# A change to a kernel

A Trainium2 kernel in raw Bass. Each change is traced through the code before it is run; then its result is given, and at the end why.

## The inputs

From the reference program:

~~~python
D_MODEL = 1024
BATCH = 1
SEQ = 256
DEPTH = 2
CHUNK = 64
N_A_LAYERS = DEPTH // 2
N_B_LAYERS = DEPTH - N_A_LAYERS
A_HEADS = 8
A_HEAD_K = 128
A_HEAD_V = 128
A_QK_WIDTH = A_HEADS * A_HEAD_K
A_V_WIDTH = A_HEADS * A_HEAD_V
A_CONV = 4
A_CONV_WIDTH = 2 * A_QK_WIDTH + A_V_WIDTH
A_IN_WIDTH = 2 * A_QK_WIDTH + 2 * A_V_WIDTH + 2 * A_HEADS
B_HEADS = 16
B_HEAD_DIM = 64
B_WIDTH = B_HEADS * B_HEAD_DIM
LEFT_CHUNKS = 8
BAND = (LEFT_CHUNKS + 1) * CHUNK
REL_CLIP = 256
FFN_DIM = 2816
FFN_CONV = 3
EPS = 1e-6
NEG_INF = -1e30
DEPTH_2 = 1
CTX_LEN = 256
GRID_W = 64
RET_HEADS = 4
RET_DK = 128
RET_DV = 128
RET_CHUNK = 128
RET_W = RET_HEADS * RET_DV
RET_SCALE = RET_DK ** -0.5
ATT_HEADS = 8
ATT_KV_HEADS = 2
ATT_GROUP = ATT_HEADS // ATT_KV_HEADS
ATT_HD = 64
ATT_W = ATT_HEADS * ATT_HD
ATT_SCALE = ATT_HD ** -0.5
Q_BLOCK = 128
MIX_W = RET_W + ATT_W
D_FF = 4 * D_MODEL
ROPE_BASE = 10000.0
RQ_OFF = 0
RK_OFF = RQ_OFF + RET_HEADS * RET_DK
RG_OFF = RV_OFF + RET_W
def setup_inputs(seed=0):
    out = dict(first_inputs(seed))
    for name, value in second_inputs(seed + 1).items():
        if name != "x":
            out[name + "_2"] = value
    return out
def setup_inputs(seed=0):
    import zlib
    import numpy as np
    out = dict(_drawn_inputs(seed))
    spreads = {}
    factors = {'a_out_norm': 4.377,
     'kv_norm': 8.0,
     'b_norm': 8.0,
     'b_rel_bias': 4.945,
     'f_norm': 2.922,
     'f_conv_b': 5.925,
     'final_norm': 2.784,
     'norm1_g_2': 8.0,
     'norm2_g_2': 8.0,
     'ret_gn_g_2': 8.0,
     'q_norm_g_2': 8.0,
     'k_norm_g_2': 8.0,
     'final_norm_g_2': 2.738}
    for name, (base, spread) in spreads.items():
        noise = np.random.default_rng([zlib.crc32(name.encode()), seed]).standard_normal(out[name].shape)
        drawn = base * np.exp(spread * noise) if base else spread * noise
        out[name] = jnp.asarray(drawn.astype(out[name].dtype))
    for name, factor in factors.items():
        out[name] = (out[name] * factor).astype(out[name].dtype)
    return out
~~~

## The kernel

This version passes the check below. Parts that the changes do not touch are left out, as marked.

~~~python
from contextlib import ExitStack, contextmanager
import numpy as np
import concourse.bass as bass
from concourse import mybir
F32 = mybir.dt.float32
F32R = mybir.dt.float32r
ALU = mybir.AluOpType
ACT = mybir.ActivationFunctionType
AX = mybir.AxisListType.X
P = 128
SEQ = 256
TT = SEQ // P
D = 1024
KD = D // P
# ... lines 15 to 23 left out
RET_H = 4
ATT_H, ATT_KV, ATT_D = 8, 2, 64
FF2_TILES = 4 * D // P
# ... lines 27 to 48 left out
MOD_RING = 3
# ... lines 50 to 79 left out
for _name in ("qkv", "wo_a", "up0", "wo_b", "up1", "wo_c", "ff1"):
    STAGED[_name] = _s
    _s += BLOCKS[_name][1]
STAT = {n: i for i, n in enumerate(("a", "f0", "kv", "f1", "ctx", "x2", "n1", "n2", "fin"))}
TURN = {n: i for i, n in enumerate(("a", "f0", "kv", "f1", "ctx", "n1", "n2"))}
SCALED = {n: i for i, n in enumerate(("a", "f0", "kv", "q", "f1", "ctx", "n1", "n2"))}
GAINED = {n: i for i, n in enumerate(("a", "f0", "kv", "q", "f1"))}
SHIFTED = {n: i for i, n in enumerate(("ctx", "n1", "n2"))}
READY = {}
_c = 0
for _name in SCALED:
    READY[_name] = _c
    _c += 4
NORMED = {n: i for i, n in enumerate(("a", "ctx", "n1", "n2"))}
TAPS = {"up0": 0, "up1": 44}
DOWN_TURN_BANKS = (4, 6, 5, 7)
RES = {"down0": 4, "down1": 8, "x2": 10, "ff2": 14, "fin": 16}
PRODS = {"down0": 0, "down1": 22}
ACTS = {"down0": 0, "down1": 22, "ff2": 44}
AUX = 4
TOK_HEAD = [(16, 0), (20, 0), (8, 0), (12, 0), (16, 1), (20, 1)]
TOK_BANK = (4, 5, 6, 7, 6, 7)
DECAYS = (2, 3, 0, 1)
RET_BANKS = (0, 3, 0, 3)
RET_OUT = (2, 2, 2, 1)
ATT_PAIR = ((4, 5), (6, 7))
BAND_Y = 4
BAND_PAIRS = B_HEADS // 2
ATT_Y = BAND_Y + BAND_PAIRS
RET_Y = ATT_Y + ATT_H
class Steps:
    def __init__(self, eng, sem):
        self.eng, self.sem, self.n, self.base = eng, sem, 0, 0
    def put(self, ins):
        ins.then_inc(self.sem, 1)
        self.n += 1
        return self.n
    def wait(self, n):
        self.eng.wait_ge(self.sem, self.base + n)
    def do(self, ins):
        self.wait(self.put(ins))
    @contextmanager
    def loop(self, i, turns, each):
        first = self.n
        self.base = i * each
        yield
        assert self.n - first == each, (self.n - first, each)
        self.base = 0
        self.n = first + turns * each
def turns(eng, count, body, steps=None, each=0, between=None, before_last=None):
    head = count % 4 or 4
    for j in range(head):
        body(0, j)
    if between:
        between()
    n = (count - head) // 4
    tail = 4 if n == 1 or before_last else 0
    n -= tail // 4
    if n > 0:
        with eng.Fori(0, n) as i:
            if steps is None:
                for j in range(4):
                    body(i, head + j)
            else:
                with steps.loop(i, n, 4 * each):
                    for j in range(4):
                        body(i, head + j)
    for j in range(count - tail, count) if count > head else ():
        if before_last and j == count - 1:
            before_last()
        body(0, j)
def one(m):
    return bass.ds(m, 1)
def build(nc, a, out):
    with ExitStack() as ctx:
        def sb(name, shape, dt=F32, where=ctx):
            return where.enter_context(nc.sbuf_tensor(name, shape, dt))
        def sem(name):
            return ctx.enter_context(nc.semaphore(name))
        raw = sb("raw", [P, RAW, 1024])
# ... lines 160 to 165 stand in the diff
        cst = sb("cst", [P, N_CONSTS])
        rows_a = sb("rows_a", [P, 152])
        stage = sb("stage", [P, 2, 2, SEQ])
        cv = sb("cv", [P, 2, 2, SEQ])
        gate1 = sb("gate1", [P, D])
        gate2 = sb("gate2", [P, D])
        modc = sb("modc", [P, MOD_TILES, 2])
        gate_cols = sb("gate_cols", [P, 2, KD])
        gs1 = sb("gs1", [P, KD, 2])
        gs2 = sb("gs2", [P, KD])
        ssq = sb("ssq", [P, TT])
        ssq_part = sb("ssq_part", [P, TT])
        msq = sb("msq", [P, TT])
        rstd = sb("rstd", [P, TT])
        sqp = sb("sqp", [P, TT, 4])
        rd = sb("rd", [P, TT, SEQ])
        rdiag, rcol = rd[:, 0], rd[:, 1]
        sqf = sb("sqf", [P, TT, 2])
        q4 = sb("q4", [P, 2, TT])
# ... lines 185 to 215 stand in the diff
        hf, = place(16, ("hf", [P, TT, D]))
        zL, = place(0, ("zL", [P, KD, SEQ], F32R))
        zH = yH
        with ExitStack() as s:
            sb("pad_m", [P, 2 * TT * D], where=s)
            baw = sb("baw", [P, KD, 16], where=s)
            baH = sb("baH", [P, KD, 16], F32R, where=s)
            baL = sb("baL", [P, KD, 16], F32R, where=s)
        with ExitStack() as s:
            tok = sb("tok", [P, TT, QKV_TILES, HK], where=s)
            feat = sb("feat", [P, QKV_TILES, SEQ], where=s)
            T_ = sb("T_", [P, 16, P], where=s)
            MT = sb("MT", [P, 16, P], where=s)
            U_ = sb("U_", [P, 16, P], where=s)
            AT = sb("AT", [P, 16, P], where=s)
            zs = sb("zs", [P, TT, D], where=s)
            sm = sb("sm", [P, 24, 24], where=s)
            r32 = sb("r32", [P, 3, 32], where=s)
            modw = sb("modw", [P, MOD_RING, D], where=s)
            b8 = sb("b8", [P, 3, 16, 8], where=s)
        a8, t8, d8 = b8[:, 0], b8[:, 1], b8[:, 2]
        sel = stage[:].rearrange("p a b n -> p (a b n)")[:, 0:7 * P].rearrange("p (k n) -> p k n", k=7)
# ... lines 238 to 244 stand in the diff
            aL = sb("aL", [P, SPLIT, SEQ], F32R, where=s)
            rows_f = sb("rows_f", [P, D], where=s)
        with ExitStack() as s:
            p_b = sb("p_b", [P, 2, 4, 384], where=s)
            pT_b = sb("pT_b", [P, 2, 4, 384], where=s)
# ... lines 250 to 255 stand in the diff
            st_b = sb("st_b", [P, 2, 3, 8], where=s)
        ps = [ctx.enter_context(nc.psum_tensor(f"ps{b}", [P, 512], F32)) for b in range(8)]
        x_in = sem("x_in")
        consts_in = sem("consts_in")
        slab_in = sem("slab_in")
        slab_masked = sem("slab_masked")
        early_in = sem("early_in")
        late_in = sem("late_in")
        final_in = sem("final_in")
        unit_in = [sem(f"unit_in{i}") for i in range(RAW)]
        hi_done = sem("hi_done")
        lo_done = sem("lo_done")
        unit_done = sem("unit_done")
        bank_free = sem("bank_free")
        unstaged = sem("unstaged")
        silu_done = sem("silu_done")
        prod_done = sem("prod_done")
        a_hi = sem("a_hi")
        a_lo = sem("a_lo")
        sq_done = sem("sq_done")
        ms_done = sem("ms_done")
        rstd_done = sem("rstd_done")
        xn_done = sem("xn_done")
        turned = sem("turned")
        val_dve = sem("val_dve")
        x_bank = sem("x_bank")
        r_dve = sem("r_dve")
        r_pe = sem("r_pe")
        r_done = sem("r_done")
        tap_done = sem("tap_done")
        half_done = sem("half_done")
        hf_done = sem("hf_done")
        win_done = sem("win_done")
        x_hi = sem("x_hi")
        x_ready = sem("x_ready")
        res_done = sem("res_done")
        act_s = sem("act_s")
        dve_s = sem("dve_s")
        pool_s = sem("pool_s")
        c_ready = sem("c_ready")
        ba_done = sem("ba_done")
        ba_rows = sem("ba_rows")
        cond_ready = sem("cond_ready")
        cond_in = sem("cond_in")
        mod_in = [sem(f"mod_in{i}") for i in range(MOD_RING)]
        mod_used = sem("mod_used")
        gate_dve = sem("gate_dve")
        gate_out = sem("gate_out")
        gate_in = sem("gate_in")
        out_done = sem("out_done")
        g_act = sem("g_act")
        g_dve = sem("g_dve")
        g_sum = sem("g_sum")
        tok_pe = sem("tok_pe")
        tok_act = sem("tok_act")
        q_sq = sem("q_sq")
        q_ss = sem("q_ss")
        q_eps = sem("q_eps")
        sel_pool = sem("sel_pool")
        a8_pool = sem("a8_pool")
        a8_dve = sem("a8_dve")
        sel_pe = sem("sel_pe")
        arg_dve = sem("arg_dve")
        up_exp = sem("up_exp")
        k_scale = sem("k_scale")
        dg_pool = sem("dg_pool")
        diff_dve = sem("diff_dve")
        arg_pool = sem("arg_pool")
        row_pe = sem("row_pe")
        exp_act = sem("exp_act")
        kq_pe = sem("kq_pe")
        m_dve = sem("m_dve")
        at_dve = sem("at_dve")
        mt_pe = sem("mt_pe")
        mt_act = sem("mt_act")
        kk_pe = sem("kk_pe")
        u_pe = sem("u_pe")
        u_act = sem("u_act")
        dbl_pe = sem("dbl_pe")
        dbl_dve = sem("dbl_dve")
# ... lines 336 to 389 left out
        gate_hbm = nc.dram_tensor("gate_rows", (2, D), F32, kind="Internal").ap()
        def mod_tile(m):
            return (modw if m < MOD_LATE else modw2)[:, m % MOD_RING]
# ... lines 393 to 399 left out
        def _(sp):
# ... lines 401 to 407 left out
            def feature_major(name, w, at):
                wk = w.rearrange("(k p) n -> p k n", p=P)
                def body(i, j):
                    for f in range(2):
                        unit(i, 8, U(name) + 2 * j + f, wk[:, :, bass.ds(at(i * 4 + j, f), P)], KD)
# ... lines 413 to 420 left out
            def win_units():
                wk = a["w_in_2"][0].rearrange("(k p) n -> p k n", p=P)
                c = U("win")
                for o, n in WIN:
                    kk = 1024 // n
                    for k in range(0, KD, kk):
# ... lines 427 to 438 left out
            token_major("z", a["a_w_in"][0], 3 * D)
# ... lines 440 to 444 left out
            token_major("v", a["w_kv"], D)
# ... lines 446 to 457 left out
        def _(pe):
# ... lines 459 to 476 left out
            def feature_major(name, x, between=None, n=None):
                def body(i, j):
# ... lines 479 to 481 left out
                    for f in range(2):
                        w = [y.rearrange("p (k n) -> p k n", k=KD) for y in w_unit(i, 8, U(name) + 2 * j + f)]
                        for k in range(KD):
                            if n and isinstance(i, int) and j == 0 and f == 0 and k % 2 == 0:
                                pe.wait_ge(x_ready, READY[n] + k // 2 + 1)
                            last = three(b[:, f * SEQ:(f + 1) * SEQ], [y[:, k] for y in w],
                                         [y[:, k] for y in x], k == 0, k == KD - 1)
# ... lines 489 to 546 left out
            def turn_rows(n, rows=xn):
                for t in range(TT):
                    pe.wait_ge(xn_done, 2 * NORMED[n] + t + 1)
                    for k in range(KD):
# ... lines 551 to 741 left out
            def win_pe(X, C):
# ... lines 743 to 763 left out
                def states():
                    pe.wait_ge(m_ck, 4)
                    pe.wait_ge(bank_free, bw + 12)
                    for d in range(2):
                        for n in range(RET_H):
# ... lines 769 to 793 left out
                def att_scores(i):
# ... lines 795 to 799 left out
                    for t in range(TT):
                        mm(ps[ATT_PAIR[s][t]][:], aqT[64 * s:64 * s + 64, j, t * P:(t + 1) * P],
# ... lines 802 to 820 left out
                def ret_scores(x):
# ... lines 822 to 824 left out
                    for j in range(TT):
                        last = mm(ps[RET_BANKS[x]][:, j * SEQ:(j + 1) * SEQ], rkT[:, n, j * P:(j + 1) * P], rqT[:, n],
                                  start=True, stop=True)
                    last.then_inc(m_s, 1)
                def ret_outputs(x):
# ... lines 830 to 837 left out
                    for d, o in enumerate((b[:, 256:512], ps[RET_BANKS[x]][:, 0:256])):
                        for t in range(TT):
                            last = mm(o[:, t * P:(t + 1) * P], rqT[:, n, t * P:(t + 1) * P], s_fb[:, d, n], start=True, stop=True)
                    last.then_inc(m_o, 1)
                def ret_turn(part):
                    pe.wait_ge(y_rows, part + 1)
                    pe.wait_ge(m_od, 3 + part)
                    for f in range(2):
                        for t in range(TT):
                            o = f * SEQ + t * P
                            tr = nc.tensor.transpose(ps[2 + part][:, o:o + P], o_r[:, t, DECAYS[2 * part + f]], ident)
# ... lines 849 to 925 left out
            X, Y = [xH, xL], [yH, yL]
            X, Y = [xH, xL], [yH, yL]
# ... lines 928 to 931 left out
            for k in range(KD):
                last = three(ps[AUX][0:16, 0:SEQ], [baH[:, k], baL[:, k]], [y[:, k] for y in X], k == 0, k == KD - 1)
# ... lines 934 to 953 left out
            feature_major("up1", Y, n="f1", between=lambda: turn_rows("ctx", ctx_in))
            ready("ctx")
            down("down1", F_TILES)
            win_pe(X, [xcH, xcL])
            pe.wait_ge(m_od, RET_H)
# ... lines 959 to 963 left out
        def _(act):
# ... lines 965 to 990 left out
            def added(name, n, gain, after=None):
# ... lines 992 to 998 left out
                for j in range(4):
                    if j >= 2:
                        turned_pair(n, n, j - 2, AUX + j - 2, gain, yH)
# ... lines 1002 to 1008 left out
                    if j == 3:
                        for b in (2, 3):
                            turned_pair(n, n, b, AUX + b, gain, yH)
# ... lines 1012 to 1215 left out
            def win_act():
# ... lines 1217 to 1228 left out
                def decay(x):
# ... lines 1230 to 1233 left out
                    for d, name in enumerate(("fwd", "bwd")):
                        o, n = TABLES[name][0], DECAYS[x]
                        last = fn(wt[:, d], tb[:, o:o + 512], ACT.Exp, scale=lg[:, 4 * d + n:4 * d + n + 1])
# ... lines 1237 to 1254 left out
                def ret_stats(part, step):
# ... lines 1256 to 1259 left out
                    for x in (2 * part, 2 * part + 1):
                        for t in range(TT):
                            o, c, n = o_r[:, t, DECAYS[x]], slice(2 * x + t, 2 * x + t + 1), 2 * x + t
# ... lines 1263 to 1279 left out
                for k in range(4):
                    for t in range(TT):
                        o = TABLES["pos"][0] + 2 * k + t
                        last = fn(dec[:, k, t], lg[:, 4 * (k % 2):4 * (k % 2) + 4], ACT.Exp, scale=tb[:, o:o + 1])
# ... lines 1284 to 1301 left out
                for b in range(2):
                    act.wait_ge(q_turn, b + 1)
                    cp(aqT[:, 2 * b:2 * b + 2].rearrange("p a b -> p (a b)"), ps[4 + b][:]).then_inc(q_tact, 1)
# ... lines 1305 to 1317 left out
                for d in range(2):
                    act.wait_ge(m_state, d + 1)
                    cp(s_fb[:, d].rearrange("p a b -> p (a b)"), ps[1 + d][:], scale=HK ** -0.5).then_inc(m_sact, 1)
# ... lines 1321 to 1329 left out
                ret_turned(1, 1, rkT)
# ... lines 1331 to 1340 left out
                ret_turned(3, 0, rqT)
# ... lines 1342 to 1373 left out
            act.dma_start(baw[:], a["a_w_in"][0].rearrange("(k p) n -> p k n", p=P)[:, :, 4 * D:4 * D + 16]).then_inc(early_in, 16)
# ... lines 1375 to 1393 left out
            def ffn(l):
                up, down_ = f"up{l}", f"down{l}"
                if l == 1:
                    act.wait_ge(late_in, 64)
                    squares("ctx", ctx_in, xvc[:].rearrange("p (t k) n -> p t (k n)", t=TT))
# ... lines 1399 to 1416 left out
                turns(act, BLOCKS[up][1], body, before_last=first_tiles(down_), between=None if l == 0 else lambda: scaled(
                    "ctx", "ctx", lambda k: gs1[:, k, 1:2], lambda k: modc[:, k, 1:2], xcH, xvc))
# ... lines 1419 to 1443 left out
            def two_norms(c):
                for src, mark, base, o, junk in ((h, res_done, RES["down1"] - 4, sqp, xn[:]),
                                                 (hf, hf_done, 0, sqf, xv[:].rearrange("p (t k) n -> p t (k n)", t=TT))):
                    for t in range(TT):
                        act.wait_ge(mark, base + 2 * c + t + 1)
                        q = fn(junk[:, t, c * 512:(c + 1) * 512], src[:, t, c * 512:(c + 1) * 512], ACT.Square, scale=D ** -0.5,
# ... lines 1450 to 1464 left out
        def _(pool):
# ... lines 1466 to 1474 left out
            def mod_fetch(products, tiles=MOD_LATE):
                while fetched[0] < tiles and (fetched[0] < MOD_RING or mod_before(fetched[0] - MOD_RING + 1) <= products):
                    m = fetched[0]
                    fetched[0] += 1
                    if m >= MOD_RING:
                        pool.wait_ge(mod_used, mod_before(m - MOD_RING + 1))
                    pool.dma_start(mod_tile(m), a["w_mod_t"][m * P:(m + 1) * P, :]).then_inc(mod_in[m % MOD_RING], 16)
# ... lines 1482 to 1546 left out
            pool.dma_start(row_f1[:], a["rows_c"][:, 0:1024].partition_broadcast(P).rearrange("p a n -> p (a n)")).then_inc(late_in, 16)
            pool.dma_start(ctx_in[:], a["ctx_2"].rearrange("o (t p) d -> p (o t) d", p=P)).then_inc(late_in, 16)
            pool.dma_start(tb[:], a["tables"]).then_inc(late_in, 16)
            pool.dma_start(rows_c[:], a["rows_c"][:, 1024:1664].partition_broadcast(P).rearrange("p a n -> p (a n)")).then_inc(late_in, 16)
# ... lines 1551 to 1568 left out
            for t in range(TT):
                last = ptt(sg[:, t], sg[:, t], rows_c[:, 0:512], ALU.mult)
# ... lines 1571 to 1574 left out
            pool.wait_ge(m_o, RET_H)
# ... lines 1576 to 1579 left out
            pool.dma_start(rows_f[:], a["rows_c"][:, 1664:2688].partition_broadcast(P).rearrange("p a n -> p (a n)")).then_inc(final_in, 16)
            norm("fin")
        @block.vector
        def _(dve):
# ... lines 1584 to 1603 left out
            def mod_sums(n):
                for _ in range(n):
                    m, v = mod_at.pop(0)
                    if v == mod_products(m) - 1:
                        dve.wait_ge(mod_in[m % MOD_RING], 16 * (m // MOD_RING + 1))
# ... lines 1609 to 1625 left out
            def normed(n, src, o=None):
# ... lines 1627 to 1629 left out
                ts(msq[:], ssq[:], 1.0 / D, EPS, ALU.mult, ALU.add).then_inc(ms_done, 1)
# ... lines 1631 to 1663 left out
            def down(name, count, gate=None):
# ... lines 1665 to 1681 left out
                for c in range(2):
# ... lines 1683 to 1696 left out
                    if name == "down1":
                        for t in range(TT):
                            cc = slice(c * 512, (c + 1) * 512)
                            dve.wait_ge(res_done, RES[name] - 4 + 2 * c + t + 1)
                            tt(hf[:, t, cc], h[:, t, cc], row_f1[:, cc], ALU.mult).then_inc(hf_done, 1)
# ... lines 1702 to 1714 left out
            def added(name, n, gain, after=None):
                for j in range(4):
                    if j >= 2:
                        turned_pair(n, j - 2, AUX + j - 2, gain, yH, yL)
# ... lines 1719 to 1723 left out
                    else:
                        for b in (2, 3):
                            turned_pair(n, b, AUX + b, gain, yH, yL)
# ... lines 1727 to 1732 left out
            def mean_square(n, parts):
                dve.wait_ge(sq_done, 2 * STAT[n] + 2)
                st.do(nc.vector.tensor_reduce(ssq_part[:], sqp[:, :, 0:parts], AX, ALU.add))
                ts(msq[:], ssq_part[:], 1.0 / D, EPS, ALU.mult, ALU.add).then_inc(ms_done, 1)
# ... lines 1737 to 1966 left out
            def win_dve():
# ... lines 1968 to 1982 left out
                def query_squares(t):
                    x, _ = heads(t)
# ... lines 1985 to 1995 left out
                def key_rows(t):
                    x, xc = heads(t)
                    kn = rows_c[:, 576:640]
# ... lines 1999 to 2006 left out
                def query_rows(t):
                    x, _ = heads(t)
                    dve.wait_ge(pw_out, 5 + t)
                    st.do(tt(x[:, 0:8], x[:, 0:8], bc(st_a[:, t, 1, 0:8], ATT_D), ALU.mult))
                    st.do(tt(x[:, 0:8], x[:, 0:8], rep(rows_c[:, 512:576], 8), ALU.mult))
# ... lines 2012 to 2027 left out
                def rotate(first, t, count):
# ... lines 2029 to 2031 left out
                    u, w = (wt[:, y, 0:256].rearrange("p (n c) -> p n c", n=4) for y in range(2))
# ... lines 2033 to 2039 left out
                def decay(x):
                    dve.wait_ge(m_w, x + 1)
                    st.put(tt(wt[:, 0], wt[:, 0], table("ge"), ALU.mult))
                    st.do(tt(wt[:, 1], wt[:, 1], table("le"), ALU.mult))
                    tt(sT[DECAYS[x]], wt[:, 0], wt[:, 1], ALU.add).then_inc(m_wd, 1)
# ... lines 2045 to 2072 left out
                def ret_out(x):
                    n, b = DECAYS[x], ps[RET_OUT[x]]
                    dve.wait_ge(m_o, x + 1)
                    st.do(nc.vector.tensor_copy(o_r[:, :, n], b[:, 0:256].rearrange("p (t c) -> p t c", t=TT)))
                    for t in range(TT):
                        st.put(stt(o_r[:, t, n], b[:, 256 + t * P:256 + (t + 1) * P], dec[:, 0, t, n:n + 1],
                                   o_r[:, t, n], ALU.mult, ALU.add))
                    st.wait(st.n)
                    for t in range(TT):
                        last = stt(o_r[:, t, n], ps[RET_BANKS[x]][:, t * P:(t + 1) * P], dec[:, 1, t, n:n + 1],
                                   o_r[:, t, n], ALU.mult, ALU.add)
                    last.then_inc(m_od, 1)
                def ret_stats(part, step):
# ... lines 2086 to 2095 left out
                    else:
# ... lines 2097 to 2099 left out
                        o2 = o_r[:, :, n:n + 2].rearrange("p t n c -> p t (n c)")
# ... lines 2101 to 2146 left out
                ret_turned(2, 2, rkT)
# ... lines 2148 to 2159 left out
                ret_turned(4, 3, rqT)
# ... lines 2161 to 2199 left out
            def by_tiles(gate):
                return gate[:].rearrange("p (n k) -> p k n", k=KD)
            def table(name, t=None):
                o, n = TABLES[name]
                return tb[:, o:o + n] if t is None else tb[:, o + t * n // 2:o + (t + 1) * n // 2]
# ... lines 2205 to 2260 left out
            def ffn(l):
# ... lines 2262 to 2268 left out
                def body(i, j):
# ... lines 2270 to 2292 left out
                    elif l == 1:
                        normed("ctx", ctx_in, lambda t: ts(ctx_in[:, t], ctx_in[:, t], rstd[:, t:t + 1], None,
                                                           ALU.mult).then_inc(xn_done, 1))
                turns(dve, BLOCKS[up][1], body, st, 2 * F_TAPS - 3, before_last=first_tiles(f"down{l}"), between=None if l == 0 else lambda: scaled(
                    "ctx", "ctx", lambda k: gs1[:, k, 1:2], lambda k: modc[:, k, 1:2], xcH, xcL, xvc))
# ... lines 2298 to 2360 left out
def constants():
# ... lines 2362 to 2366 left out
    parts = [np.eye(P), np.ones((P, P)), i <= j, np.where(j < i, 0.0, NEG), np.where(j >= i, 0.0, NEG), *joins,
# ... lines 2368 to 2385 left out
def lay_out(v):
# ... lines 2387 to 2394 left out
    g["rows_c"] = flat([v["final_norm"], v["ret_gn_g_2"], v["q_norm_g_2"], v["k_norm_g_2"], v["final_norm_g_2"]])
# ... lines 2396 to 2398 left out
def program(nc, arrays):
    aps = {n: nc.dram_tensor(f"in_{n}", x.shape, mybir.dt.from_np(x.dtype), kind="ExternalInput").ap()
           for n, x in arrays.items()}
    out = nc.dram_tensor("out", (1, SEQ, D), F32, kind="ExternalOutput").ap()
# ... lines 2403 to 2411 left out
~~~

## The check

Each version is built for the chip and then run in the instruction-level simulator with its race detector on. The run must end, and the outputs must be finite and agree with the reference within bounds. A version can fail by a data race, a semaphore race, a deadlock, NaN or inf, wrong values, a read of memory that it has not written, or a refusal by the build. The simulator fills memory that was never written with NaN and refuses most reads of bytes that still belong to an earlier tile.

## Change 1, to the kernel above

~~~diff
--- before.py
+++ after.py
@@ -160,6 +160,7 @@
         wH = sb("wH", [P, SPLIT, 1024], F32R)
         wL = sb("wL", [P, SPLIT, 1024], F32R)
         h = sb("h", [P, TT, D])
+        sb("gap_x", [P, 56])
         xH = sb("xH", [P, KD, SEQ], F32R)
         xL = sb("xL", [P, KD, SEQ], F32R)
         cols = sb("cols", [P, N_COLS])
@@ -185,31 +186,32 @@
         r4 = sb("r4", [P, 2, TT])
         mhalf = sb("mhalf", [P, 32])
         lg = sb("lg", [P, 8])
+        sb("gap_places", [P, 56])
         def place(kib, *names):
             with ExitStack() as s:
                 if kib:
-                    sb(f"pad_{names[0][0]}", [P, kib * 256], where=s)
+                    sb(f"pad_{names[0][0]}", [P, int(kib * 256)], where=s)
                 return [sb(*n, where=s) for n in names]
         xn, xv, qk_t, rv, sg, aqkv, cakv = place(
             0, ("xn", [P, TT, D]), ("xv", [P, KD, SEQ]), ("qk_t", [P, TT, D]), ("rv", [P, TT, 512]), ("sg", [P, TT, 512]),
             ("aqkv", [P, TT, 768]), ("cakv", [P, TT, 256]))
         akT, dec, st_r, st_a, st_p = place(
             40, ("akT", [P, 512]), ("dec", [P, 4, TT, RET_H]), ("st_r", [P, 4, 8]), ("st_a", [P, TT, 2, 12]), ("st_p", [P, 3, 4]))
-        yL, = place(22, ("yL", [P, KD, SEQ], F32R))
-        yH, = place(48, ("yH", [P, KD, SEQ], F32R))
-        row_f1, = place(44, ("row_f1", [P, D]))
-        ctx_in, xcH, xcL, xvc, wt, tb, rows_c = place(
-            56, ("ctx_in", [P, TT, D]), ("xcH", [P, KD, SEQ], F32R),
+        yL, = place(22.15625, ("yL", [P, KD, SEQ], F32R))
+        yH, = place(47.90625, ("yH", [P, KD, SEQ], F32R))
+        row_f1, = place(43.75, ("row_f1", [P, D]))
+        ctx_in, _, xcH, xcL, xvc, wt, tb, rows_c = place(
+            56, ("ctx_in", [P, TT, D]), ("gap_xc", [P, 24]), ("xcH", [P, KD, SEQ], F32R),
             ("xcL", [P, KD, SEQ], F32R), ("xvc", [P, KD, SEQ]), ("wt", [P, 2, 512]), ("tb", [P, N_TABLES]),
             ("rows_c", [P, 640]))
         ckv, aqn, asq = place(0, ("ckv", [P, TT, D]), ("aqn", [P, TT, 10, ATT_D]), ("asq", [P, 12, ATT_D]))
-        aqT, = place(44, ("aqT", [P, 4, SEQ]))
+        aqT, = place(43.75, ("aqT", [P, 4, SEQ]))
         rope, = place(56, ("rope", [P, TT, D]))
         rqT, rkT, sT01, o_r, kcn, rt = place(
-            64, ("rqT", [P, RET_H, SEQ]), ("rkT", [P, RET_H, SEQ]), ("sT01", [P, 2, 512]), ("o_r", [P, TT, RET_H, P]),
+            64.09375, ("rqT", [P, RET_H, SEQ]), ("rkT", [P, RET_H, SEQ]), ("sT01", [P, 2, 512]), ("o_r", [P, TT, RET_H, P]),
             ("kcn", [P, TT, 2, ATT_D]), ("rt", [P, 4, 10, 32]))
-        s_fb, = place(81, ("s_fb", [P, 2, RET_H, P]))
-        sT3, = place(86, ("sT3", [P, 512]))
+        s_fb, = place(81.09375, ("s_fb", [P, 2, RET_H, P]))
+        sT3, = place(86.09375, ("sT3", [P, 512]))
         sT = (sT01[:, 0], sT01[:, 1], rd[:].rearrange("p a n -> p (a n)"), sT3[:])
         ap_, = place(8, ("ap_", [P, 2, TT, 512]))
         apT = [x[:].rearrange("p a b n -> p (a b) n") for x in (stage, cv)]
@@ -238,7 +240,7 @@
         q_sq_rows = tok[:, :, 0:8].rearrange("p t h n -> p h t n")
         P_ = feat[:, 16:24, :].rearrange("p a (b c) -> p (a b) c", b=2)
         dG = [zs[:, g // 2, (g % 2) * 512:(g % 2 + 1) * 512].rearrange("p (a b) -> p a b", a=4) for g in range(4)]
-        modw2, = place(80, ("modw2", [P, MOD_RING, D]))
+        modw2, = place(80.09375, ("modw2", [P, MOD_RING, D]))
         with ExitStack() as s:
             act_a = sb("act_a", [P, FF2_TILES, SEQ], where=s)
             aH = sb("aH", [P, SPLIT, SEQ], F32R, where=s)
@@ -250,6 +252,7 @@
             kT = sb("kT", [P, KD, SEQ], where=s)
             qT = sb("qT", [P, KD, SEQ], where=s)
             vt = sb("vt", [P, TT, D], where=s)
+            sb("gap_x2", [P, 8], where=s)
             x2H = sb("x2H", [P, KD, SEQ], F32R, where=s)
             x2L = sb("x2L", [P, KD, SEQ], F32R, where=s)
             slab = sb("slab", [P, B_HEADS, SEQ], where=s)
~~~

### Trace

1. The diff, hunk by hunk.
 - `gap_x` [P, 56]: 224 B before `xH`, so every later address rises 224 B.
 - `gap_places` [P, 56]: 224 B more before the overlay base. The base moves 448 B. Below, offsets are KiB from that base.
 - `int(kib * 256)`: fractional pads become element counts.
 - `yL` 22 to 22.15625; `yH` (also `zH`) 48 to 47.90625; `row_f1` and `aqT` 44 to 43.75.
 - `gap_xc` [P, 24]: 96 B after `ctx_in`, so `xcH`, `xcL`, `xvc`, `wt`, `tb`, `rows_c` rise 96 B.
 - The `rqT` group goes to 64.09375, `s_fb` to 81.09375, `sT3` to 86.09375, `modw2` to 80.09375.
 - `gap_x2` [P, 8]: 32 B after `vt`, moving `x2H`, `x2L`, `slab`, `st_b`. No semaphore, PSUM bank, shape or index changes.

2. Are the pads legal? 22.15625 * 256 = 5672, 47.90625 * 256 = 12264, 43.75 * 256 = 11200, 64.09375 * 256 = 16408, 80.09375 * 256 = 20504, 81.09375 * 256 = 20760, 86.09375 * 256 = 22040. All are whole, so `int` drops nothing. The byte offsets are multiples of 32, and the Trainium skill asks only that an operand start at a multiple of its element size, 4 B here. The unpacking has eight names (`ctx_in, _, xcH, ...`) for eight tuples. The discarded `_` is never accessed.

3. Space. The growth above the base is at most 96 B in the context chain, or 32 B in the band stack, on top of 448 B. `N_TABLES`, `RAW` and `SPLIT` are in left-out lines, so the total cannot be formed. Half a KiB is small, but it stays an unclosed minor risk.

4. The context and window chain. Now `ctx_in` 56–64, `xcH` 64.094–72.094, `xcL` –80.094, `xvc` –88.094, `wt` –92.094. The group at 64.094 holds `rqT` (4 KiB) –68.094, `rkT` –72.094, `sT01` –76.094, `o_r` –80.094, `kcn` –81.094, `rt` –86.094. `s_fb` is 81.094–85.094, on `rt` as before; `sT3` is 86.094–88.094, ending exactly where `wt` begins. `modw2`, 12 KiB, is 80.094–92.094 and ends where `tb` begins. Everything moved by the same 96 B, so overlaps inside this set are unchanged. `rope` at 56–64 touches none of them.

5. `yH` moves down 96 B. Does it meet `row_f1` or `aqT`? Each is 4 KiB: 43.75 + 4 = 47.75, below 47.906. `akT` and its companions end at 42 KiB + 128 + 128 + 192 + 48 B, about 42.48, below 43.75. Both neighbours are clear.

6. New overlap: `yH` with `feat`. `tok` fills 0–24 and `feat` 24–48 (24 tiles of 256 floats, as `feat[:, 16:24, :]` indicates), so `yH[:, 0, 0:24]` now lies on `feat[:, 23, 232:256]`, the end of `P_`. `yH` receives the residual rows, transposed and scaled by the norm's gain, after the first mixer. Those rows follow the output projection, which needs every head's result; `yL` already overlaid `feat` from 24 upwards. The data path through the residual and the transposes puts the old uses first.

7. New overlap: `yH` with `vt`. The band stack is `p_b` 0–12, `pT_b` 12–24, `kT` 24–32, `qT` 32–40, `vt` 40–48. Could `yH` still be needed when `vt` is written? `yL` lies on `kT` and `yH` lay exactly on `x2H`, so the Y pair was not a live input across these buffers. The printed use `feature_major("up1", Y, n="f1", ...)` follows the band layer, whose projection consumed the `vt` products. The up0 reads of Y precede its residual and hence the kv normalisation that feeds the value projection.

8. New overlap: `yL`'s tail, 30–30.156, with `sg[:, 1]`, whose t = 1 half starts at 30. Does `sg` get written while `yL` is read? In PE order up1 reads Y, then `down("down1", F_TILES)`, then `win_pe(X, [xcH, xcL])` produces the window projections from X and C. `sg` is a product of the window stage, and its t = 0 half lay on `yL` already. `hf` at 16–24 is written under `res_done` of down1, also after up1.

9. `rows_f`. It follows `act_a` (32 KiB), `aH` and `aL`, each `SPLIT` KiB. With SPLIT = 4 it sits at 40–44 and gains a 256 B overlap with `aqT`/`row_f1`; with 6 it would be 44–48 and meet `zH`. SPLIT is not printed. The unit calls in `feature_major` step 8 per loop turn, which suits a ring dividing 8, making 4 plausible, not proved. For 4, the earlier buffer at 40–42 is `akT`, the attention key of the pair whose query is `aqT`; any wait that protected `akT` from the `rows_f` DMA also covers the last score matmul that reads `aqT`. `row_f1` was read in down1, long before. The printed `pool.wait_ge(m_o, RET_H)` precedes that DMA; its companions are left out.

10. `gap_x2`. `x2H` 48.031–56.031, `x2L` –64.031, `slab` (16 KiB) –80.031. `x2H`'s last 32 B now meet `ctx_in[:, 0, 0:8]`. Can the `ctx_in` DMA arrive first? `x2L` was under `ctx_in` before, and the split product `three` reads the high and low parts of a tile together, so the protection of `x2L` goes with the same matmul groups. `x2L`'s tail falls on `gap_xc`, untouched by anyone.

11. `slab`'s tail, 80–80.031, now meets `zs[:, 0, 0:8]`, since `T_`, `MT`, `U_`, `AT` fill 48–80 and `zs` starts at 80. Formerly `slab` covered only `U_` and `AT`. If the slab fill waited only for those, `zs`, the gate rows, could still be live. The fill and its wait are among left-out lines, so no printed line fails or closes this. `modw2` at 80.094 starts above `slab`'s end, and `st_b` (192 B) reaches 80.219, where it overlapped `modw2` before.

12. Weighing: every moved name keeps its shape and legality, and the new overlaps are between buffers separated by a layer or a stage in the printed order. The riskiest is `slab` over `zs`, with no printed closing line; then `rows_f` through SPLIT. Both would show as a data race. For the risk at `yL`/`sg`, the PE sequence `up1`, `down1`, `win_pe` closes it. The offsets look chosen to keep neighbours apart, and a pass is the likelier forecast.

Verdict before the run: it passes the check (chance of passing: 68 in 100).

### Result

The version passed the check. It also gave the right result on a Trainium2 chip.

## Why change 1 passed

A near version failed with a data race:

~~~text
RaceCondition: Single-core race (core 0)
WRITE(kcn) without proper synchronization with prior op READ(xcL) which is PE instruction #5151, but this WRITE is only synchronized with PE instructions through #5115.
Prior Instruction I-4484 :  PE Matmult out=[dt.float32@ps2_set:[[512, 128], [1, 512]]] in=[dt.float32r@wH_set+1536:[[4096, 128], [1, 512]], dt.float32r@xcL_set+1920:[[2048, 128], [1, 128]]] start_tensor_calc=False stop_tensor_calc=True tile_size=(128, 128) tile_position=(0, 0)  update:S[win_done]++1
[cut]
~~~

From that version to this one:

~~~diff
--- before.py
+++ after.py
@@ -209,8 +209,8 @@
         rope, = place(56, ("rope", [P, TT, D]))
         rqT, rkT, sT01, o_r, kcn, rt = place(
-            64, ("rqT", [P, RET_H, SEQ]), ("rkT", [P, RET_H, SEQ]), ("sT01", [P, 2, 512]), ("o_r", [P, TT, RET_H, P]),
+            64.09375, ("rqT", [P, RET_H, SEQ]), ("rkT", [P, RET_H, SEQ]), ("sT01", [P, 2, 512]), ("o_r", [P, TT, RET_H, P]),
             ("kcn", [P, TT, 2, ATT_D]), ("rt", [P, 4, 10, 32]))
-        s_fb, = place(81, ("s_fb", [P, 2, RET_H, P]))
-        sT3, = place(86, ("sT3", [P, 512]))
+        s_fb, = place(81.09375, ("s_fb", [P, 2, RET_H, P]))
+        sT3, = place(86.09375, ("sT3", [P, 512]))
         sT = (sT01[:, 0], sT01[:, 1], rd[:].rearrange("p a n -> p (a n)"), sT3[:])
         ap_, = place(8, ("ap_", [P, 2, TT, 512]))
~~~

The tight spot is the border between `xcL` and `kcn`. `gap_xc` pushes `xcL` up 96 B, so it now occupies 72.09375 to 80.09375 KiB. `kcn` follows four 4 KiB buffers in the `rqT` group, so it starts 16 KiB above that group's base. With `64.09375` that is 80.09375, exactly where `xcL` ends. In the kernel before the change both met at 80 in the same way, so no wait was needed between them.

The near version kept `64`. `kcn` then began at 80 and covered the last 24 floats of `xcL`, elements 2024 to 2047. The message names that pair: `WRITE(kcn)` against a PE read of `xcL_set+1920` with 128 elements, 1920 to 2047. The read is #5151, while the write was ordered only through #5115. That matmul updates `win_done`. The write is likely in `key_rows`; the message does not name its line.

The rule comes from the message: a write over bytes that an earlier PE matmul reads must be synchronized with that matmul. Here separate addresses remove the need. `81.09375` and `86.09375` move `s_fb` and `sT3` by the same 96 B, so they keep their places relative to `rt` and `wt`. No run shows `s_fb` or `sT3` left behind alone.

The trace in hindsight. The forecast was right. Step 4 decided it: its ends, `xcL` "–80.094" and `kcn` "–81.094", put `kcn`'s start on `xcL`'s end, though that border was not singled out.

Step 4's closing lines are false of `ctx_in`, which it lists: `ctx_in` stayed at 56–64, and `rope` covers it exactly, as before the change. Step 10 is false only where it calls the bytes of `gap_xc` "untouched by anyone". By the layout in step 11, `U_` starts at 64 and covers those bytes. Step 11 is false that `slab` "covered only `U_` and `AT`": at 64–80 it also lay on `xcH` and `xcL`. Step 12's "The riskiest is `slab` over `zs`" misses the border that the near run broke.

Steps 6, 7, 9, 10 and 11 rested partly on left-out waits. The pass shows no race reported there and no space refusal. The message's `wH` row of 4096 elements fixes `SPLIT` at 4, as step 9 guessed.

To carry over. When a gap shifts one chain of overlaid buffers, recompute in bytes each border where a separately placed group abutted it, here `xcL` and `kcn`. Buffers that only touched may have no wait between them, so even a 96 B overlap can race.
